# A change to a kernel

A Trainium2 kernel in Tile. Each change is traced through the code before it is run; then its result is given, and at the end why.

## The inputs

From the reference program:

~~~python
D_MODEL = 1024
BATCH = 1
SEQ = 256
DEPTH = 2
GRID_W = 64
CTX_LEN = 256
EPS = 1e-6
N_DIR = 2
D_CONV = D_MODEL // 4
D_MLSTM = D_MODEL // 2
D_LRU = D_MODEL // 4
D_MIX = D_CONV + D_MLSTM + D_LRU
CONV_WIDTH = 31
MLSTM_HEADS = 4
MLSTM_HD = D_MLSTM // MLSTM_HEADS
MLSTM_CHUNK = 128
LRU_HEADS = 4
LRU_BW = D_LRU // LRU_HEADS
LRU_CONV_WIDTH = 4
LRU_C = 8.0
SPLITS = (D_CONV, D_CONV, D_MLSTM, D_MLSTM, D_MLSTM, D_MLSTM,
          N_DIR * MLSTM_HEADS, N_DIR * MLSTM_HEADS, D_LRU, D_LRU)
IN_COLS = sum(SPLITS)
N_GROUPS = 4
EXPERTS_PER_GROUP = 4
N_EXPERTS = N_GROUPS * EXPERTS_PER_GROUP
TOP_K = 2
D_EXPERT = 512
kernel_name = 'hybrid_conv_mlstm_rglru_hmoe_dit'
~~~

The reference program's inputs, by name, type and shape:

~~~text
x: float32 [1, 256, 1024]
c: float32 [1, 1024]
ctx: float32 [1, 256, 1024]
c_ctx: float32 [1024]
w_mod: float32 [2, 1024, 6144]
b_mod: float32 [2, 6144]
norm1_g: float32 [2, 1024]
norm2_g: float32 [2, 1024]
w_in: float32 [2, 1024, 3088]
conv_w: float32 [2, 31, 256]
conv_b: float32 [2, 256]
conv_ln_g: float32 [2, 256]
conv_ln_b: float32 [2, 256]
mlstm_b_i: float32 [2, 2, 4]
mlstm_b_f: float32 [2, 2, 4]
mlstm_norm_g: float32 [2, 512]
lru_conv_w: float32 [2, 2, 4, 256]
lru_conv_b: float32 [2, 2, 256]
lru_w_a: float32 [2, 2, 4, 64, 64]
lru_b_a: float32 [2, 2, 256]
lru_w_x: float32 [2, 2, 4, 64, 64]
lru_b_x: float32 [2, 2, 256]
lru_lambda: float32 [2, 2, 256]
w_out: float32 [2, 1024, 1024]
w_rg: float32 [2, 1024, 4]
b_rg: float32 [2, 4]
w_re: float32 [2, 1024, 16]
b_re: float32 [2, 16]
w_gate: float32 [2, 16, 1024, 512]
w_up: float32 [2, 16, 1024, 512]
w_down: float32 [2, 16, 512, 1024]
final_g: float32 [1024]
~~~

## The kernel

This version passes the check below. Parts that the changes do not touch are left out, as marked.

~~~python
from contextlib import ExitStack
import concourse.bass as bass
import concourse.tile as tile
from concourse import mybir
from concourse._compat import with_exitstack
F32 = mybir.dt.float32
F32R = mybir.dt.float32r
I32 = mybir.dt.int32
AF = mybir.ActivationFunctionType
OP = mybir.AluOpType
AX = mybir.AxisListType
P = 128
D = 1024
KC = 8
NE = 16
EPS = 1e-6
BIG = 1e30
DH = 128
NTAP = 31
C_IDENT, C_MB0, C_MB1, C_TRI0, C_TRI1, C_STRICT, C_IOTA = [128 * i for i in range(7)]
C_MISC = 128 * 7
NCONST = C_MISC + 32
RING = 7
OVER = 6
RING2 = (1, 1)
ORDER = [4 * g + j for j in range(4) for g in (0, 2, 1, 3)]
@with_exitstack
def hybrid_kernel(ctx, tc, x, c, cx, c_ctx, w_mod, b_mod, norm1_g, norm2_g, w_in, conv_w, conv_b, conv_ln_g,
                  conv_ln_b, mlstm_b_i, mlstm_b_f, mlstm_norm_g, lru_conv_w, lru_conv_b, lru_w_a, lru_b_a,
                  lru_w_x, lru_b_x, lru_lambda, w_out, w_rg, b_rg, w_re, b_re, w_gate, w_up, w_down, final_g,
                  consts, out, dbg=None):
    nc = tc.nc
    V, S, G, T = nc.vector, nc.scalar, nc.gpsimd, nc.tensor
    keep = ctx.enter_context(tc.tile_pool(name="keep", bufs=1))
    ring = ctx.enter_context(tc.tile_pool(name="ring", bufs=RING))
    dram = ctx.enter_context(tc.tile_pool(name="dram", bufs=1, space=bass.MemoryType.DRAM))
    box = {}
    def show(name, ap):
        if dbg is not None and name in dbg:
            nc.sync.dma_start(dbg[name], ap)
    Yd = dram.tile([NE, P, D], F32, name="Yd", tag="Yd")
    cnt = [0]
    def bank(shape=(P, 512)):
        cnt[0] += 1
        return box["ps"].tile(list(shape), F32, tag="ps", name=f"ps{cnt[0]}", bufs=box["nps"])
    def kt(shape, dt=F32, name=None, tag=None, bufs=1):
        return keep.tile(list(shape), dt, name=name, tag=tag or name, bufs=bufs)
    blob = kt([P, NCONST], name="blob")
    nc.scalar.dma_start(blob[:, 0:P], consts[:, 0:P])
    ident = blob[:, C_IDENT:C_IDENT + P]
    maskb = [blob[:, C_MB0:C_MB0 + P], blob[:, C_MB1:C_MB1 + P]]
    tri = [blob[:, C_TRI0:C_TRI0 + P], blob[:, C_TRI1:C_TRI1 + P]]
# ... lines 53 to 58 left out
    def halves(a):
        return a[0].rearrange("(i p) d -> p i d", p=P)
    def hload(a, name, tag, pool=None):
        t = (pool or keep).tile([P, 2, D], F32, name=name, tag=tag, bufs=1)
        nc.sync.dma_start(t, halves(a))
        return t
    def pair(tag, name, dt=F32):
        return [kt([P, 4, 512], dt, name=f"{name}{h}", tag=f"{tag}{h}") for h in "ab"]
    ones = kt([P, P], name="ones")
    V.memset(ones, 1.0)
    def rows(a, s, **kw):
        return a.rearrange(s, **kw)
    r1 = "l (k p) -> (l k) p"
    r2 = "l d (k p) -> (l d k) p"
    groups = [
# ... lines 74 to 77 left out
        [("bm1", rows(b_mod[1], "(k p) -> k p", p=P)), ("ba", rows(lru_b_a, r2, p=P)),
         ("bx", rows(lru_b_x, r2, p=P)), ("lam", rows(lru_lambda, r2, p=P)),
         ("lcw", rows(lru_conv_w, "l d j (k p) -> (l d j k) p", p=P))],
        [("cw", rows(conv_w, "l j (k p) -> (l j k) p", p=P))],
    ]
    col = {}
    rtall = kt([P, 4, P], name="rtall", tag="uLa")
    rts = []
    for gi, grp in enumerate(groups):
        rt = rtall[:, gi]
        o = 0
        for name, ap in grp:
# ... lines 90 to 92 left out
            o += n
        rts.append((rt, o))
        if gi == 1:
            nc.scalar.dma_start(blob[:, P:], consts[:, P:])
    def columns(gi):
        rt, o = rts[gi]
        pc = kt([P, o], name=f"pc{gi}")
        ps = bank()
        T.transpose(ps[:, :o], rt[:o, :], ident[:o, :o])
        V.tensor_copy(pc, ps[:, :o])
        for name, _ in groups[gi]:
            _, o0, n = col[name]
            col[name] = pc[:, o0:o0 + n]
    cS = kt([P, KC, 32], name="cS")
    V.memset(cS, 0.0)
    cwh = kt([P, 2 * NTAP * 2], name="cwh")
# ... lines 109 to 111 left out
    def first_columns():
        columns(0)
        S.activation(cS[:, :, 0], col["c"], AF.Silu)
        S.activation(cS[:, :, 1], col["cc"], AF.Silu)
    def other_columns():
        for gi in (1, 2, 3):
            columns(gi)
        V.tensor_scalar(cwh, col["cw"], 0.5, None, op0=OP.mult)
        for name, t in halfs.items():
            V.tensor_scalar(t, col[name], 0.5, None, op0=OP.mult)
# ... lines 122 to 124 left out
        V.tensor_scalar(lt, lam, -1.0, 0.0, op0=OP.mult, op1=OP.max)
        V.scalar_tensor_tensor(lsp, lam, -1.0, lam, op0=OP.mult, op1=OP.min)
        S.activation(lsp, lsp, AF.Exp)
        S.activation(lsp, lsp, AF.Ln, bias=onec)
        V.tensor_tensor(lsp, lsp, lt, op=OP.add)
        V.tensor_scalar(scol, lsp, -4.0, None, op0=OP.mult)
        V.tensor_scalar(snh, lsp, 2.0, None, op0=OP.mult)
    bif, brt = [], []
    for l in range(2):
        t = kt([P, 16], name=f"bif{l}")
        nc.scalar.dma_start(t[:, 0:8], mlstm_b_i[l].rearrange("d h -> (d h)").partition_broadcast(P))
        nc.scalar.dma_start(t[:, 8:16], mlstm_b_f[l].rearrange("d h -> (d h)").partition_broadcast(P))
        bif.append(t)
        t = kt([P, 20], name=f"brt{l}")
        nc.scalar.dma_start(t[:, 0:4], b_rg[l].partition_broadcast(P))
        nc.scalar.dma_start(t[:, 4:20], b_re[l].partition_broadcast(P))
        brt.append(t)
    modc = [kt([P, 48, 2], name=f"modc{l}") for l in range(2)]
    s1 = [kt([P, KC, 2], name=f"s1_{l}") for l in range(2)]
    s2 = [kt([P, KC, 2], name=f"s2_{l}") for l in range(2)]
    wn = [0]
    def wtile(src, shape, pool=None):
        wn[0] += 1
        t = (pool or ring).tile(list(shape), F32, tag="w", name=f"w{wn[0]}")
        nc.sync.dma_start(t, src)
        return t
    def split(eng, hi, lo, raw):
        S.copy(hi, raw)
        eng.tensor_tensor(lo, raw, hi.bitcast(F32), op=OP.subtract)
    def wsplit(w, a):
        raw = wcols(w, a)
        wn[0] += 1
        hi, lo = [ring.tile([P, KC, 256], F32R, tag="w", name=f"w{wn[0]}{p}") for p in "hl"]
        for hf in range(2):
            sl = slice(4 * hf, 4 * hf + 4)
            split((V, G)[hf], hi[:, sl], lo[:, sl], raw[:, sl])
        return hi, lo
    def wcols(w, a, n=256):
        return wtile(w[:, a:a + n].rearrange("(k p) f -> p k f", p=P), [P, KC, n])
    def mod_mm(l, q, tmp):
        ps = bank()
        for hf in range(2):
            w = wcols(w_mod[l], q * 512 + hf * 256)
            for k in range(KC):
                j = k % 4
                T.matmul(ps[32 * j:32 * j + 32, hf * 256:hf * 256 + 256], cS[:, k, :], w[:, k, :],
                         start=(k < 4), stop=(k >= 4))
        mp = tmp.tile([P, 512], F32, tag="t2", name=f"mp{l}_{q}")
        S.copy(mp, ps)
        return mp
    def mod_fin(l, q, mp):
        ps2 = bank([P, 4, P])
        for f in range(4):
            T.transpose(ps2[:, f, :], mp[:, f * P:f * P + P], ident)
        mc = modc[l][:, 4 * q:4 * q + 4, :]
        V.tensor_reduce(mc, ps2.rearrange("p f (j m) -> p f m j", m=32)[:, :, 0:2, :], axis=AX.X, op=OP.add)
        b = col[f"bm{l}"][:, 4 * q:4 * q + 4]
        V.tensor_tensor(mc, mc, b.unsqueeze(2).to_broadcast([P, 4, 2]), op=OP.add)
    def mod_pair(l, q, tmp):
        mod_fin(l, q, mod_mm(l, q, tmp))
    def mod_scale(dst, l, ch, g):
        for m in range(2):
            V.scalar_tensor_tensor(dst[l][:, :, m], modc[l][:, 8 * ch:8 * ch + 8, m], 1.0,
                                   col[g][:, 8 * l:8 * l + 8], op0=OP.add, op1=OP.mult)
    def gate_rows(l, ch, pool, tag, ms, bufs=1):
        g = {}
        for m in ms:
            t = pool.tile([P, D], F32, tag=tag, name=f"gr{l}_{ch}_{m}", bufs=bufs)
            for hf in range(2):
                ps = bank()
                for f in range(4):
                    k = 8 * ch + 4 * hf + f
                    T.transpose(ps[:, f * P:f * P + P], modc[l][:, k, m:m + 1].to_broadcast([P, P]), ident)
                S.copy(t[:, hf * 512:hf * 512 + 512], ps)
            g[m] = t
        return g
    def rstd_of(src, tmp, tag="t4"):
        cnt[0] += 1
        ss = tmp.tile([P, 4], F32, tag="sm", name=f"ss{cnt[0]}")
        junk = tmp.tile([P, D], F32, tag=tag, name=f"jk{cnt[0]}")
        S.activation(junk, src, AF.Square, accum_out=ss[:, 0:1])
        V.tensor_scalar(ss[:, 1:2], ss[:, 0:1], 1.0 / D, EPS, op0=OP.mult, op1=OP.add)
        G.tensor_tensor(ss[:, 2:3], ss[:, 1:2], mhalf[:, 0:1], op=OP.pow)
        return ss[:, 2:3], junk
    def norm_nat(h, tmp, tag="t4"):
        xs = []
        for i in range(2):
            r, xn = rstd_of(h[:, i, :], tmp, tag)
            V.tensor_scalar(xn, h[:, i, :], r, None, op0=OP.mult)
            xs.append(xn)
        return xs
    def norm_T(xs, m, l, sc, ch, dst, lo, c0, perm, tmp):
        for kp in range(4):
            ps = bank([P, 2, 2, P])
            for kk in range(2):
                k = 2 * kp + kk
                for i in range(2):
                    T.transpose(ps[:, kk, i, :], xs[i][:, k * P:k * P + P], ident)
            k2 = slice(2 * (kp % 2), 2 * (kp % 2) + 2)
            d = dst[kp // 2][:, k2, c0:c0 + 256]
            if lo is None:
                raw = d
            else:
                cnt[0] += 1
                raw = tmp.tile([P, 2, 256], F32, "t2", f"un{cnt[0]}")
            for kk in range(2):
                k = 2 * kp + kk
                o = raw[:, kk]
                src = ps[:, kk].rearrange("p i t -> p (i t)")
                if perm:
                    o = o.rearrange("p (w r) -> p r w", r=4)
                    src = src.rearrange("p (r w) -> p r w", r=4)
                if kk == 0:
                    S.activation(o, src, AF.Identity, bias=modc[l][:, 8 * ch + k, m:m + 1],
                                 scale=sc[l][:, k, m:m + 1])
                else:
                    V.tensor_scalar(o, src, sc[l][:, k, m:m + 1], modc[l][:, 8 * ch + k, m:m + 1],
                                    op0=OP.mult, op1=OP.add)
            if lo is not None:
                split(V, d, lo[kp // 2][:, k2, c0:c0 + 256], raw)
    def thin1(w, srcs, nt, tmp, name):
        ps = bank()
        n = nt * P
        for si, src in enumerate(srcs):
            for k in range(KC):
                j = k % 4
                T.matmul(ps[32 * j:32 * j + 32, :n], w[:, k, :], src[k // 4][:, k % 4, :n],
                         start=(si == 0 and k < 4), stop=(si == len(srcs) - 1 and k >= 4))
        sb = tmp.tile([P, 512], F32, tag="t2", name=f"{name}s")
        S.copy(sb[:, :n], ps[:, :n])
        return sb
    def thin2(sb, nt):
        ps2 = bank([P, 4, P])
        for i in range(nt):
            T.transpose(ps2[:, i, :], sb[:, i * P:i * P + P], ident)
        return ps2.rearrange("p i (j m) -> p i m j", m=32)[:, 0:nt]
    def mixer(l, hs, fill):
        last = l == 1
        nseq = 1 if last else 2
        NO = 256 * nseq
        nto = 2 * nseq
        with tc.tile_pool(name=f"mx{l}", bufs=1, reuse_waits="tile") as mx, \
                tc.tile_pool(name=f"mp{l}", bufs=1, space=bass.MemoryType.PSUM, reuse_waits="tile") as mps:
            box["ps"], box["nps"] = mps, 8
            NB = {"t2": 4, "t4": 4, "q4": 6, "sm": 4}
            class tmp:
                @staticmethod
                def tile(shape, dt, tag, name, bufs=None):
                    return mx.tile(list(shape), dt, tag=tag, name=name, bufs=bufs or NB[tag])
            def t4(name, shape):
                return tmp.tile(shape, F32, "t4", f"{name}{l}")
            def q4(name, shape):
                return tmp.tile(shape, F32, "q4", f"{name}{l}")
            def t2(name, shape=(P, 512)):
                return tmp.tile(shape, F32, "t2", f"{name}{l}")
            def sm(name, shape, dt=F32, tag=None):
                return mx.tile(list(shape), dt, name=f"{name}{l}", tag=tag or name)
            def pump(n=1):
                for _ in range(n):
                    late = box.pop("late", None)
                    if fill:
                        box["late"] = fill.pop(0)(tmp)
                    if late:
                        late()
# ... lines 289 to 304 left out
            def U(u, k):
                return u[k // 4][:, k % 4, :]
            def zT(w, c0, n):
                ps = bank()
                hi, lo = w
                j = 0
                for a, b in ((hi, uh), (lo, uh), (hi, ul)):
                    for k in range(KC):
                        T.matmul(ps[:, :n], a[:, k, c0:c0 + P], U(b, k)[:, :n], start=(j == 0), stop=(j == 3 * KC - 1))
                        j += 1
                return ps
            def znat(ws, i):
                ps = bank()
                for hp, (hi, lo) in enumerate(ws):
                    j = 0
                    for a, b in ((hi, uh), (lo, uh), (hi, ul)):
                        for k in range(KC):
                            T.matmul(ps[:, 256 * hp:256 * hp + 256], U(b, k)[:, i * P:i * P + P], a[:, k, :],
                                     start=(j == 0), stop=(j == 3 * KC - 1))
                            j += 1
                return ps
# ... lines 326 to 338 left out
            AB = sm("AB", [P, 4, 64])
# ... lines 340 to 345 left out
            LT = sm("LT", [64, 4])
# ... lines 347 to 354 left out
            def gates1():
                gt["s"] = thin1(w16, [[t.bitcast(F32) for t in u] for u in (uh, ul)], 4, tmp, f"g{l}")
            def gates2():
                pg = thin2(gt["s"], 4)
                V.tensor_reduce(ig, pg[:, :, 0:16, :], axis=AX.X, op=OP.add)
                V.tensor_tensor(ig, ig, bif[l][:, None, :].to_broadcast([P, 4, 16]), op=OP.add)
                V.tensor_scalar(fm, ig[:, :, 8:16], 0.0, None, op0=OP.min)
                V.scalar_tensor_tensor(fe, ig[:, :, 8:16], -1.0, ig[:, :, 8:16], op0=OP.mult, op1=OP.min)
                S.activation(fe, fe, AF.Exp)
                S.activation(fe, fe, AF.Ln, bias=onec)
                for d in range(2):
                    V.tensor_tensor(Lf[:, :, 32 * d:32 * d + 4], fm[:, :, 4 * d:4 * d + 4],
                                    fe[:, :, 4 * d:4 * d + 4], op=OP.subtract)
# ... lines 368 to 381 left out
            def gates4():
                AT = t2("AT", (64, 4, P))
# ... lines 384 to 387 left out
                MT = t2("MT", (64, 4, P))
# ... lines 389 to 400 left out
            def gates5():
                pmn = bank([P, 4, 64])
                for i in range(4):
                    T.transpose(pmn[:, i, :], gt["MT"][:, i, :], ident[:64, :64])
                for d in range(2):
                    V.tensor_copy(Mn[:, :, 4 * d:4 * d + 4], pmn[:, :, 32 * d:32 * d + 4])
                V.tensor_tensor(emt, Mn, Bn, op=OP.add)
                S.activation(emt, emt, AF.Exp, scale=-1.0)
# ... lines 409 to 503 left out
            def st_tile(i):
                pS = bank([P, 4, P])
                for hd in range(4):
                    T.matmul(pS[:, hd, :], kT[:, hd, i * P:i * P + P], qT[:, hd, i * P:i * P + P],
                             start=True, stop=True)
                STs[i] = tmp.tile([P, 4, P], F32, "st", f"st{l}_{i}", 2)
                S.copy(STs[i], pS)
# ... lines 511 to 517 left out
            def chunk_a(n):
# ... lines 519 to 521 left out
                for d in range(2):
# ... lines 523 to 525 left out
                    for hd in range(4):
                        T.transpose(pM[:, hd, :], Mn[:, i, 4 * d + hd:4 * d + hd + 1].to_broadcast([P, P]), ident)
                    e = P - 1 if d == 0 else 0
                    nx = tmp.tile([P, 16], F32, "nx", f"nx{l}_{n}_{d}", 6)
# ... lines 530 to 533 left out
                    if n < 3:
# ... lines 535 to 542 left out
                        for hd in range(4):
                            T.transpose(pk[:, hd, :], kT[:, hd, i * P:i * P + P], ident)
                        for hd in range(4):
                            S.activation(kw[:, hd, :], pk[:, hd, :], AF.Copy, scale=nx[:, 8 + hd:9 + hd])
                    if outp:
                        X = X2_[:, d]
# ... lines 549 to 560 left out
            def chunk_b(n):
                for d in range(2):
                    i, outp, nx, kw, X, qs = ch_[n, d]
                    Cd = Cs[d]
                    if outp:
                        dn = tmp.tile([P, 8], F32, "dn", f"dn{l}_{n}_{d}", 4)
                        nums = []
                        for hp in range(2):
# ... lines 569 to 574 left out
                            V.tensor_copy(dn[:, 2 * hp:2 * hp + 2], pN[:, :, 128])
                            nums.append(pN)
                    if n < 3:
                        for hp in range(2):
# ... lines 579 to 601 left out
            if l == 0:
                z = q4("zero", [P, D])
                G.memset(z, 0.0)
                for e in range(0, NE, 2):
                    for ee in range(2):
                        nc.sync.dma_start(Yd[e + ee, 64:P, :], z[64 * ee:64 * ee + 64, :])
            wvs = [wsplit(w_in[l], 1536 + 256 * hp) for hp in range(2)]
            def v_tile(i):
                ps = znat(wvs, i)
                S.copy(va[:, i, :, 0:P], ps.rearrange("p (h e) -> p h e", h=4))
# ... lines 612 to 618 left out
            v_tile(3)
            pump()
            chunk_b(0)
            v_tile(0)
# ... lines 623 to 626 left out
            v_tile(1)
            pump()
            xnat = t4("xnat", [P, nto, 256])
            bst = sm("bst", [P, 4, 6])
            bag = sm("bag", [P, 4, 4])
            def ln_in():
                for i in range(nto):
                    ps = bank([P, 2, P])
                    for ch in range(2):
                        T.transpose(ps[:, ch, :], acc[:, ch].rearrange("p s t -> p (s t)")[:, i * P:i * P + P], ident)
                    flat = ps.rearrange("p c e -> p (c e)")
                    V.bn_stats(bst[:, i, :], flat)
                    V.bn_aggr(bag[:, i, 0:2], bst[:, i, :])
                    V.tensor_scalar(bag[:, i, 2:3], bag[:, i, 1:2], EPS, None, op0=OP.add)
                    G.tensor_tensor(bag[:, i, 3:4], bag[:, i, 2:3], mhalf[:, 0:1], op=OP.pow)
                    V.tensor_scalar(xnat[:, i, :], flat, bag[:, i, 0:1], bag[:, i, 3:4], op0=OP.subtract, op1=OP.mult)
            def unperm(t, *src):
                if last:
                    return (t.rearrange("p (r w) -> p w r", r=4),
                            *(a.rearrange("p (w r) -> p w r", r=4) for a in src))
                return (t, *src)
            def ln_out():
                for ch in range(2):
                    ps = bank()
                    for i in range(nto):
                        T.transpose(ps[:, i * P:i * P + P], xnat[:, i, ch * P:ch * P + P], ident)
                    ci = slice(2 * l + ch, 2 * l + ch + 1)
                    y, th = t2(f"y{ch}"), t2(f"th{ch}")
                    S.activation(th[:, :NO], ps[:, :NO], AF.Tanh, scale=halfs["lg"][:, ci], bias=halfs["lb"][:, ci])
                    S.activation(y[:, :NO], ps[:, :NO], AF.Identity, scale=halfs["lg"][:, ci], bias=halfs["lb"][:, ci])
                    m = t2(f"mc{ch}")
                    o, a, b = unperm(m[:, :NO], th[:, :NO], y[:, :NO])
                    V.scalar_tensor_tensor(o, a, 1.0, b, op0=OP.add, op1=OP.mult)
# ... lines 660 to 663 left out
            def lru_gate(ch):
                ps = zT(wgl, ch * P, NO)
                g1, g2 = t2(f"g1{ch}"), t2(f"g2{ch}")
                S.copy(g1[:, :NO], ps[:, :NO])
                G.tensor_tensor(g2[:, :NO], g1[:, :NO], g1[:, :NO], op=OP.mult)
                G.tensor_tensor(g2[:, :NO], g2[:, :NO], g1[:, :NO], op=OP.mult)
                V.scalar_tensor_tensor(g2[:, :NO], g2[:, :NO], 0.044715, g1[:, :NO], op0=OP.mult, op1=OP.add)
                S.activation(g2[:, :NO], g2[:, :NO], AF.Tanh, scale=0.7978845608028654)
                V.scalar_tensor_tensor(g1[:, :NO], g2[:, :NO], 1.0, g1[:, :NO], op0=OP.add, op1=OP.mult)
                m = t2(f"ml{ch}")
                o, a, b = unperm(m[:, :NO], rh[:, ch, :], g1[:, :NO])
                V.scalar_tensor_tensor(o, a, 0.5, b, op0=OP.mult, op1=OP.mult)
                split(V, mixOh[:, 2 + ch, :], mixOl[:, 2 + ch, :], m[:, :NO])
# ... lines 677 to 683 left out
            def o_tile(i):
                ps = znat(wos, i)
                ogs[i] = og = t2(f"og{i}")
                S.activation(og, ps, AF.Tanh, scale=0.5)
                V.scalar_tensor_tensor(og, og, 1.0, ngh, op0=OP.add, op1=OP.mult)
            def fin_a(i):
                mst = tmp.tile([P, 4, 6], F32, "mst", f"mst{l}_{i}", 2)
                mag = tmp.tile([P, 4, 4], F32, "mag", f"mag{l}_{i}", 2)
# ... lines 692 to 701 left out
            def fin_b(i):
                ps = bank([P, 4, P])
                for hd in range(4):
                    T.transpose(ps[:, hd, :], hacc[:, i, hd * P:hd * P + P], ident)
                if last:
                    hi, lo = (m.rearrange("p h (r w) -> p h w r", r=4)[:, :, 32 * i:32 * i + 32, :]
                              for m in (mixM[0], mixM[1]))
                    src = ps.rearrange("p h (w r) -> p h w r", r=4)
                    for hd in range(4):
                        split(V, hi[:, hd], lo[:, hd], src[:, hd])
                else:
                    split(V, mixM[0][:, i], mixM[1][:, i], ps)
# ... lines 714 to 718 left out
            else:
                mixM[0] = sm("mixMh", [P, nto, 4, P], F32R, tag="C")
                mixM[1] = kt([P, nto, 4, P], F32R, name=f"mixMl{l}", tag="hl")
            ot = (0, 1) if last else (2, 3, 0, 1)
            for n, i in enumerate(ot):
                o_tile(i)
                fin_a(i)
                if n == 0:
                    ln_out()
                if n > 0:
                    fin_b(ot[n - 1])
            pump(100)
            mod_scale(s2, l, 4, "n2")
            fin_b(ot[-1])
# ... lines 733 to 735 left out
            def MX(p, k, i):
                if 2 <= k < 6:
                    return mixM[p][:, k - 2, i * P:i * P + P] if last else mixM[p][:, i, k - 2, :]
                return (mixOh, mixOl)[p][:, k % 4, i * P:i * P + P]
            def w_o(qd, ip):
# ... lines 741 to 744 left out
                for i in range(2):
                    j = 0
                    for a, p in ((hi, 0), (lo, 0), (hi, 1)):
                        for k in kord:
                            T.matmul(ps[:, i, :], MX(p, k, 2 * ip + i), a[:, k, :], start=(j == 0),
                                     stop=(j == 3 * KC - 1))
                            j += 1
                yt = t2(f"yt{qd}{ip}", (P, 2, 256))
                V.tensor_tensor(yt, ps, gr[ip][:, None, 256 * qd:256 * qd + 256].to_broadcast([P, 2, 256]),
                                op=OP.mult)
# ... lines 755 to 760 left out
            else:
                hs = [hload(x, "hl", "uLa"), hload(cx, "hc", "uLb")]
                for qd, ip in ((0, 1), (1, 1), (0, 0), (1, 0), (2, 1), (2, 0), (3, 1), (3, 0)):
                    w_o(qd, ip)
            for m, h in enumerate(hs):
                show(f"h{m}_a{l}", h)
        return hs
    def moe(l, hs, fill):
        last = l == 1
        NT = 2 if last else 4
        NTOK = NT * P
        with tc.tile_pool(name=f"mo{l}", bufs=1, reuse_waits="tile") as mo, \
                tc.tile_pool(name=f"op{l}", bufs=1, space=bass.MemoryType.PSUM, reuse_waits="tile") as ops:
            box["ps"], box["nps"] = ops, 6
            NB = {"t2": 3, "t4": 2, "gr": NT // 2, "sm": 4, "t8": 2}
            def mt(name, shape, dt=F32, tag=None, bufs=1):
                return mo.tile(list(shape), dt, name=f"{name}{l}", tag=tag or name, bufs=bufs)
            class tmp:
                @staticmethod
                def tile(shape, dt, tag, name, bufs=None):
                    return mo.tile(list(shape), dt, tag=tag, name=name, bufs=bufs or NB[tag])
            ne = [-1]
            slots = ["r"] * RING + ["m"] * RING2[l] + (["hl", "uTa", "uTb"], ["uLa", "uLb", "uTa", "uTb"])[l]
            def ewt(src, shape):
                wn[0] += 1
                ne[0] += 1
                kind = slots[ne[0] % len(slots)]
                if kind == "r":
                    t = ring.tile(list(shape), F32, tag="w", name=f"w{wn[0]}")
                elif kind == "m":
                    t = mo.tile(list(shape), F32, tag="w2", name=f"w{wn[0]}", bufs=RING2[l])
                else:
                    t = kt(shape, name=f"w{wn[0]}", tag=kind)
                nc.sync.dma_start(t, src)
                return t
            vT = pair("uT", f"vT{l}")
            for mm in range(NT // 2 - 1, -1, -1):
                norm_T(norm_nat(hs[mm], tmp, ("t4", "gr")[mm]), mm, l, s2, 3, vT, None, 256 * mm, False, tmp)
            pl = thin2(thin1(box["wr"], [vT], NT, tmp, f"r{l}"), NT)
            lg = mt("lg", [P, NT, 20])
            V.tensor_reduce(lg, pl[:, :, 0:20, :], axis=AX.X, op=OP.add)
            V.tensor_tensor(lg, lg, brt[l][:, None, :].to_broadcast([P, NT, 20]), op=OP.add)
            d4 = desc4[:, None, :].to_broadcast([P, NT, 4])
            def bc(t, n=4):
                return t.unsqueeze(2).to_broadcast([P, NT, n])
            m4 = [mt(f"m4_{j}", [P, NT, 4]) for j in range(6)]
            m1 = [mt(f"m1_{j}", [P, NT]) for j in range(8)]
            def first_max(src, oh, mx_):
                V.tensor_reduce(mx_, src, axis=AX.X, op=OP.max)
                V.tensor_tensor(oh, src, bc(mx_), op=OP.is_ge)
                V.tensor_tensor(oh, oh, d4, op=OP.mult)
                V.tensor_reduce(m1[7], oh, axis=AX.X, op=OP.max)
                V.tensor_tensor(oh, oh, bc(m1[7]), op=OP.is_equal)
# ... lines 814 to 817 left out
            V.tensor_reduce(m1[1], eg, axis=AX.X, op=OP.add)
            e16 = mt("e16", [P, NT, 4, 4])
            for i in range(NT):
                V.tensor_tensor(e16[:, i], lg[:, i, 4:20].rearrange("p (g j) -> p g j", g=4),
# ... lines 822 to 833 left out
            V.tensor_tensor(w2, w1, m1[4], op=OP.mult)
            A1 = mt("A1", [P, NT, 4, 4])
            A2 = mt("A2", [P, NT, 4, 4])
            for i in range(NT):
                for A, oh in ((A1, oh1), (A2, oh2)):
# ... lines 839 to 841 left out
            AA = mt("AA", [P, NT, NE])
            V.tensor_tensor(AA, A1, A2, op=OP.add)
            vh = mt("vh", [P, NT, D], F32R)
            vl = mt("vl", [P, NT, D], F32R)
            for i in range(NT):
                for hf in range(2):
                    ps = bank()
                    for f in range(4):
                        T.transpose(ps[:, f * P:f * P + P], vT[hf][:, f, i * P:i * P + P], ident)
                    sl = slice(512 * hf, 512 * hf + 512)
                    S.copy(vh[:, i, sl], ps)
                    V.tensor_tensor(vl[:, i, sl], ps, vh[:, i, sl].bitcast(F32), op=OP.subtract)
            AAf = AA.rearrange("p i e -> p (i e)")
            pp = bank([P, 2, NT, NE])
            T.matmul(pp[:, 0].rearrange("p i e -> p (i e)"), strict, AAf, start=True, stop=True)
            T.matmul(pp[:, 1].rearrange("p i e -> p (i e)"), ones, AAf, start=True, stop=True)
            run = mt("run", [P, NT, NE])
            pos = mt("pos", [P, NT, NE])
            V.tensor_copy(run[:, 0, :], pp[:, 1, 0, :])
            for i in range(1, NT):
                V.tensor_tensor(run[:, i, :], run[:, i - 1, :], pp[:, 1, i, :], op=OP.add)
            V.tensor_copy(pos[:, 0, :], pp[:, 0, 0, :])
            V.tensor_tensor(pos[:, 1:, :], run[:, 0:NT - 1, :], pp[:, 0, 1:, :], op=OP.add)
            pm1 = mt("pm1", [P, NT, NE])
            V.scalar_tensor_tensor(pm1, pos, 1.0, AA, op0=OP.add, op1=OP.mult)
            cnti = mt("cnti", [P, NE + 1], I32)
            cntf = mt("cntf", [P, NE + 1])
            V.tensor_copy(cntf[:, 0:NE], run[:, NT - 1, :])
            V.tensor_reduce(cntf[:, NE:NE + 1], cntf[:, 0:NE], axis=AX.X, op=OP.max)
            V.tensor_copy(cnti, cntf)
            fits = mt("fits", [P, NT, NE])
            V.tensor_scalar(fits, pos, float(P) - 0.5, None, op0=OP.is_lt)
            row = mt("row", [P, NT, NE])
            V.tensor_tensor(row, pos, fits, op=OP.mult)
            V.tensor_tensor(row, row, ebase[:, None, :].to_broadcast([P, NT, NE]), op=OP.add)
            rowf = mt("rowf", [P, 2, NT])
            rowi = mt("rowi", [P, 2, NT], I32)
            wsel = mt("wsel", [P, 2, NT])
            Wt = mt("Wt", [P, NT, NE])
            wtmp = mt("wtmp", [P, NT, NE])
            for cc, (A, w) in enumerate(((A1, w1), (A2, w2))):
                V.tensor_tensor(wtmp, A, row, op=OP.mult)
                V.tensor_reduce(rowf[:, cc, :], wtmp, axis=AX.X, op=OP.add)
                V.tensor_tensor(wtmp, A, bc(w, NE), op=OP.mult)
                if cc == 0:
                    V.tensor_copy(Wt, wtmp)
# ... lines 888 to 894 left out
            X2 = ops.tile([P, 512], F32, name=f"X2_{l}", tag="X2")
            Y2 = ops.tile([P, 512], F32, name=f"Y2_{l}", tag="Y2")
# ... lines 897 to 899 left out
            def onehot(pr):
                P2 = tmp.tile([P, NT, 256], F32R, "t4", f"P2_{l}_{pr}")
                for j in range(2):
                    e = ORDER[2 * pr + j]
                    for i in range(NT):
                        V.tensor_scalar(P2[:, i, j * P:j * P + P], iota1, pm1[:, i, e:e + 1], None, op0=OP.is_equal)
                XT = tmp.tile([P, KC, 256], F32, "t8", f"XT{l}_{pr}")
                st[pr] = XT, P2
            def gather(pr, cp):
                XT, P2 = st[pr]
                ps = bank([P, 2, 256])
                for cc in range(2):
                    k = 2 * cp + cc
                    n = 0
                    for i in range(NT):
                        for v in (vh, vl):
                            T.matmul(ps[:, cc, :], v[:, i, k * P:k * P + P], P2[:, i, :], start=(n == 0),
                                     stop=(n == 2 * NT - 1))
                            n += 1
                if cp % 2 == 0:
                    S.copy(XT[:, 2 * cp:2 * cp + 2, :], ps)
                else:
                    V.tensor_copy(XT[:, 2 * cp:2 * cp + 2, :], ps)
            def load_w(e):
                ws = [None] * 4
                for hf in range(2):
                    for g, w in enumerate((w_gate, w_up)):
                        ws[2 * g + hf] = ewt(w[l, e, 512 * hf:512 * hf + 512, :].rearrange("(k p) f -> p k f", p=P),
                                             [P, 4, 512])
                for hf in range(2):
                    ws.append(ewt(w_down[l, e, 256 * hf:256 * hf + 256, :].rearrange("(k p) f -> p k f", p=P),
                                  [P, 2, D]))
                return ws
            def gu(x, b, ps, ws):
                XT = st[x // 2][0]
                c0 = (x % 2) * P + (0, 64, 96)[b]
                w, q = (64, 512) if b == 0 else (32, 256)
                o0 = 256 if b == 2 else 0
                for k in range(KC):
                    for t in range(P // w):
                        g, f0 = (t, 0) if b == 0 else (t // 2, 256 * (t % 2))
                        T.matmul(ps[w * t:w * t + w, o0:o0 + q], XT[:, k, c0:c0 + w],
                                 ws[2 * g + k // 4][:, k % 4, f0:f0 + q], start=(k == 0), stop=(k == KC - 1))
            def evac(x, b, ps):
                gs = tmp.tile([P, 512], F32, "t2", f"gs{l}_{x}_{b}")
                S.copy(gs, ps)
                return gs
            def act(x, b, gs):
                pt = bank([P, 4, P])
                for f in range(4):
                    T.transpose(pt[:, f, :], gs[:, f * P:f * P + P], ident)
                sg = tmp.tile([P, 4, 64], F32, "sg", f"sg{l}_{x}_{b}", 2)
                hT = tmp.tile([P, 4, 64], F32, "hT", f"hT{l}_{x}_{b}", 3)
                S.activation(sg, pt[:, :, 0:64], AF.Silu)
                V.tensor_tensor(hT, sg, pt[:, :, 64:128], op=OP.mult)
                return hT
            def down(b, hT, ps, ws):
                w, q = (64, 512) if b == 0 else (32, 256)
                o0 = 256 if b == 2 else 0
                for k in range(4):
                    if b == 0:
                        hk = hT[:, k, :]
                    else:
                        hk = hT[:, 2 * (b - 1) + k % 2, 32 * (k // 2):32 * (k // 2) + 32]
                    for t in range(P // w):
                        T.matmul(ps[w * t:w * t + w, o0:o0 + q], hk, ws[4 + k // 2][:, k % 2, q * t:q * t + q],
                                 start=(k == 0), stop=(k == 3))
            def store(x, b, ps, n_s):
                e = ORDER[x]
                Y = tmp.tile([P, 512], F32, "Y", f"Y{l}_{x}_{b}", 3)
                if b == 0:
                    S.copy(Y, ps)
                    nc.scalar.dma_start(Yd[e, 0:64, :].rearrange("s (h f) -> h s f", f=512), Y)
                else:
                    V.tensor_copy(Y, ps)
                    for c in range(2):
                        s0 = 64 + 32 * c
                        nc.scalar.dma_start(Yd[e, s0:s0 + 32, :].rearrange("s (h f) -> h s f", f=256),
                                            Y[:, 256 * c:256 * c + 256], cond=(n_s > s0))
            def overflow():
                n_any = nc.values_load(cnti[0:1, NE:NE + 1], min_val=0, max_val=NTOK)
                with tc.If(n_any > P):
                    cw = mt("cw", [P, NT, NE + 1])
                    cw2 = mt("cw2", [P, NT, NE])
                    V.memset(cw, 0.0)
                    vT = pair("uT", f"vTo{l}")
                    for i in range(NT):
                        for hf in range(2):
                            vn = tmp.tile([P, 512], F32, "t2", f"vn{i}{hf}")
                            sl = slice(512 * hf, 512 * hf + 512)
                            V.tensor_tensor(vn, vh[:, i, sl].bitcast(F32), vl[:, i, sl].bitcast(F32), op=OP.add)
                            ps = bank([P, 4, P])
                            for f in range(4):
                                T.transpose(ps[:, f, :], vn[:, f * P:f * P + P], ident)
                            V.tensor_copy(vT[hf][:, :, i * P:i * P + P], ps)
                    V.scalar_tensor_tensor(cw[:, :, 0:NE], pm1, float(P) + 0.5, Wt, op0=OP.is_gt, op1=OP.mult)
                    with tc.For_i(0, NE, 1) as ei:
                        def lw(w, a, b, shape):
                            src = w[l][bass.ds(ei, 1), a:b, :].rearrange("o (k p) f -> p (o k) f", p=P)
                            wn[0] += 1
                            t = ring.tile(shape, F32, tag="w", name=f"w{wn[0]}")
                            nc.sync.dma_start(t, src)
                            return t
                        g = [lw(w_gate, 512 * q, 512 * q + 512, [P, 4, 512]) for q in range(2)]
                        u = [lw(w_up, 512 * q, 512 * q + 512, [P, 4, 512]) for q in range(2)]
                        dn = [lw(w_down, 256 * q, 256 * q + 256, [P, 2, D]) for q in range(2)]
                        for i in range(NT):
                            pgu = [bank(), bank()]
                            for w, ps in zip((g, u), pgu):
                                for k in range(KC):
                                    T.matmul(ps, vT[k // 4][:, k % 4, i * P:i * P + P], w[k // 4][:, k % 4, :], start=(k == 0),
                                             stop=(k == KC - 1))
                            fh = mo.tile([P, 512], F32, tag="t2", name=f"fh{i}", bufs=3)
                            S.activation(fh, pgu[0], AF.Silu)
                            V.tensor_tensor(fh, fh, pgu[1], op=OP.mult)
                            V.tensor_scalar(fh, fh, cw[:, i, 0:1], None, op0=OP.mult)
                            pt = bank()
                            for f in range(4):
                                T.transpose(pt[:, f * P:f * P + P], fh[:, f * P:f * P + P], ident)
                            ht = mo.tile([P, 512], F32, tag="t2", name=f"ft{i}", bufs=3)
                            V.tensor_copy(ht, pt)
                            hh = hs[i // 2][:, i % 2, :]
                            for hf in range(2):
                                py = bank()
                                for k in range(4):
                                    T.matmul(py, ht[:, k * P:k * P + P], dn[k // 2][:, k % 2, 512 * hf:512 * hf + 512],
                                             start=(k == 0), stop=(k == 3))
                                yt = mo.tile([P, 512], F32, tag="t2", name=f"fy{i}{hf}", bufs=3)
                                sl = slice(512 * hf, 512 * hf + 512)
                                V.tensor_tensor(yt, py, gr[i // 2][:, sl], op=OP.mult)
                                V.tensor_tensor(hh[:, sl], hh[:, sl], yt, op=OP.add)
                        V.tensor_copy(cw2, cw[:, :, 1:NE + 1])
                        V.tensor_copy(cw[:, :, 0:NE], cw2)
            onehot(0)
            for cp in range(4):
                gather(0, cp)
            for x in range(NE):
                e = ORDER[x]
                ws = load_w(e)
                pr = x // 2 + 1
                more = pr < NE // 2
                if more and x % 2 == 0:
                    onehot(pr)
                n_e = T.value_load(cnti[0:1, e:e + 1], min_val=0, max_val=NTOK)
                n_s = nc.values_load(cnti[0:1, e:e + 1], engines=(mybir.EngineType.Activation,), min_val=0,
                                     max_val=NTOK)
                pa = bank()
                gu(x, 0, pa, ws)
                ga = evac(x, 0, pa)
                with tc.If(n_e > 64):
                    gu(x, 1, X2, ws)
                    with tc.If(n_e > 96):
                        gu(x, 2, X2, ws)
                gb = evac(x, 1, X2)
                if more:
                    gather(pr, 2 * (x % 2))
                hA = act(x, 0, ga)
                hB = act(x, 1, gb)
                if more:
                    gather(pr, 2 * (x % 2) + 1)
                py = bank()
                down(0, hA, py, ws)
                store(x, 0, py, n_s)
                with tc.If(n_e > 64):
                    down(1, hB, Y2, ws)
                    with tc.If(n_e > 96):
                        down(2, hB, Y2, ws)
                store(x, 1, Y2, n_s)
                if x == OVER:
                    gr = gate_rows(l, 5, mo, "gr", (0,) if last else (0, 1), NT // 2)
                    overflow()
            Yf = Yd.rearrange("e s d -> (e s) d")
            while fill:
                pend = fill.pop(0)(tmp)
                pend()
            ys = []
            for i in range(NT):
                y = tmp.tile([P, 2, D], F32, "t8", f"yl{l}_{i}") if i < 2 else \
                    kt([P, 2, D], name=f"yl{l}_{i}", tag=f"uT{'ab'[i - 2]}")
                ys.append(y)
                for cc in range(2):
                    G.indirect_dma_start(out=y[:, cc, :], out_offset=None, in_=Yf,
                                         in_offset=bass.IndirectOffsetOnAxis(ap=rowi[:, cc, i:i + 1], axis=0),
                                         bounds_check=NE * P - 1, oob_is_err=False)
            hn = [hs[0]] if last else [kt([P, 2, D], name="hn", tag="hl"), hs[1]]
            for i in range(NT):
                h, y = hs[i // 2][:, i % 2, :], ys[i]
                S.activation(y[:, 0, :], y[:, 0, :], AF.Copy, scale=wsel[:, 0, i:i + 1])
                for hf in range(2):
                    sl = slice(512 * hf, 512 * hf + 512)
                    V.scalar_tensor_tensor(y[:, 0, sl], y[:, 1, sl], wsel[:, 1, i:i + 1], y[:, 0, sl],
                                           op0=OP.mult, op1=OP.add)
                    V.tensor_tensor(y[:, 0, sl], y[:, 0, sl], gr[i // 2][:, sl], op=OP.mult)
                    G.tensor_tensor(hn[i // 2][:, i % 2, sl], h[:, sl], y[:, 0, sl], op=OP.add)
            hs = hn
            for mm, h in enumerate(hs):
                show(f"h{mm}_b{l}", h)
            if last:
                fg = tmp.tile([P, D], F32, "t4", "fg")
# ... lines 1099 to 1104 left out
    def mod_late(l, q, tmp):
        mp = mod_mm(l, q, tmp)
        def fin():
            mod_fin(l, q, mp)
            if (l, q) == (1, 3):
                mod_scale(s1, 1, 1, "n1")
        return fin
# ... lines 1112 to 1117 left out
_INS = ['x', 'c', 'ctx', 'c_ctx', 'w_mod', 'b_mod', 'norm1_g', 'norm2_g', 'w_in', 'conv_w', 'conv_b', 'conv_ln_g',
        'conv_ln_b', 'mlstm_b_i', 'mlstm_b_f', 'mlstm_norm_g', 'lru_conv_w', 'lru_conv_b', 'lru_w_a', 'lru_b_a',
        'lru_w_x', 'lru_b_x', 'lru_lambda', 'w_out', 'w_rg', 'b_rg', 'w_re', 'b_re', 'w_gate', 'w_up', 'w_down',
        'final_g']
_OUTS = [((1, 256, 1024), 'float32')]
# ... lines 1123 to 1139 left out
def kernel(**inputs):
# ... lines 1141 to 1147 left out
    for name in _INS + ['consts']:
        a = _constants() if name == 'consts' else _np.ascontiguousarray(inputs[name])
        arrays[f"in_{name}_dram"] = a
        args.append(nc.dram_tensor(f"in_{name}_dram", a.shape, _mybir.dt.from_np(a.dtype), kind="ExternalInput").ap())
    for i, (shape, dtype) in enumerate(_OUTS):
        dt = _mybir.dt.from_np(_np.dtype(dtype))
        args.append(nc.dram_tensor(f"out_{i}_dram", shape, dt, kind="ExternalOutput").ap())
    with _tile.TileContext(nc) as tc:
        hybrid_kernel(tc, *args)
    r = _run(nc, [arrays], core_ids=[0])
    got = tuple(r.results[0][f"out_{i}_dram"] for i in range(len(_OUTS)))
    return got[0]
~~~

## The check

Each version is built for the chip and then run in the instruction-level simulator with its race detector on. The run must end, and the outputs must be finite and agree with the reference within bounds. A version can fail by a data race, a semaphore race, a deadlock, NaN or inf, wrong values, a read of memory that it has not written, or a refusal by the build. The simulator fills memory that was never written with NaN and refuses most reads of bytes that still belong to an earlier tile. Tile gives a tile its slot at its first write; tiles of one tag take their slots in the order in which the code first writes them, while other ready work may be reordered; a deadlock over slots is found when the kernel is built.

## Change 1, to the kernel above

~~~diff
--- before.py
+++ after.py
@@ -21,7 +21,7 @@
 C_MISC = 128 * 7
 NCONST = C_MISC + 32
 RING = 7
-OVER = 6
+OVER = 2
 RING2 = (1, 1)
 ORDER = [4 * g + j for j in range(4) for g in (0, 2, 1, 3)]
 @with_exitstack
@@ -780,7 +780,10 @@
                 def tile(shape, dt, tag, name, bufs=None):
                     return mo.tile(list(shape), dt, tag=tag, name=name, bufs=bufs or NB[tag])
             ne = [-1]
-            slots = ["r"] * RING + ["m"] * RING2[l] + (["hl", "uTa", "uTb"], ["uLa", "uLb", "uTa", "uTb"])[l]
+            slots = ["m"] * RING2[l] + (["hl", "uTa", "uTb"], ["uLa", "uLb", "uTa", "uTb"])[l]
+            n_r = 6 * (OVER + 1) % (len(slots) + RING)
+            assert n_r <= RING
+            slots = ["r"] * n_r + slots + ["r"] * (RING - n_r)
             def ewt(src, shape):
                 wn[0] += 1
                 ne[0] += 1
@@ -793,10 +796,20 @@
                     t = kt(shape, name=f"w{wn[0]}", tag=kind)
                 nc.sync.dma_start(t, src)
                 return t
+            def pump(n=1):
+                for _ in range(n):
+                    late = box.pop("late", None)
+                    if fill:
+                        box["late"] = fill.pop(0)(tmp)
+                    if late:
+                        late()
+            pump(2)
             vT = pair("uT", f"vT{l}")
             for mm in range(NT // 2 - 1, -1, -1):
                 norm_T(norm_nat(hs[mm], tmp, ("t4", "gr")[mm]), mm, l, s2, 3, vT, None, 256 * mm, False, tmp)
-            pl = thin2(thin1(box["wr"], [vT], NT, tmp, f"r{l}"), NT)
+            rs = thin1(box["wr"], [vT], NT, tmp, f"r{l}")
+            pump()
+            pl = thin2(rs, NT)
             lg = mt("lg", [P, NT, 20])
             V.tensor_reduce(lg, pl[:, :, 0:20, :], axis=AX.X, op=OP.add)
             V.tensor_tensor(lg, lg, brt[l][:, None, :].to_broadcast([P, NT, 20]), op=OP.add)
@@ -851,6 +864,7 @@
                     sl = slice(512 * hf, 512 * hf + 512)
                     S.copy(vh[:, i, sl], ps)
                     V.tensor_tensor(vl[:, i, sl], ps, vh[:, i, sl].bitcast(F32), op=OP.subtract)
+            pump(2)
             AAf = AA.rearrange("p i e -> p (i e)")
             pp = bank([P, 2, NT, NE])
             T.matmul(pp[:, 0].rearrange("p i e -> p (i e)"), strict, AAf, start=True, stop=True)
@@ -920,16 +934,22 @@
                     S.copy(XT[:, 2 * cp:2 * cp + 2, :], ps)
                 else:
                     V.tensor_copy(XT[:, 2 * cp:2 * cp + 2, :], ps)
-            def load_w(e):
-                ws = [None] * 4
-                for hf in range(2):
-                    for g, w in enumerate((w_gate, w_up)):
-                        ws[2 * g + hf] = ewt(w[l, e, 512 * hf:512 * hf + 512, :].rearrange("(k p) f -> p k f", p=P),
-                                             [P, 4, 512])
-                for hf in range(2):
-                    ws.append(ewt(w_down[l, e, 256 * hf:256 * hf + 256, :].rearrange("(k p) f -> p k f", p=P),
-                                  [P, 2, D]))
-                return ws
+            wt = []
+            def ahead(done, less=0):
+                while len(wt) < min(6 * NE, 6 * done + len(slots) - less):
+                    x, j = divmod(len(wt), 6)
+                    e = ORDER[x]
+                    if j < 4:
+                        w, hf = (w_gate, w_up)[j % 2], j // 2
+                        src = w[l, e, 512 * hf:512 * hf + 512, :].rearrange("(k p) f -> p k f", p=P)
+                        wt.append(ewt(src, [P, 4, 512]))
+                    else:
+                        hf = j - 4
+                        src = w_down[l, e, 256 * hf:256 * hf + 256, :].rearrange("(k p) f -> p k f", p=P)
+                        wt.append(ewt(src, [P, 2, D]))
+            def load_w(x):
+                g0, u0, g1, u1, d0, d1 = wt[6 * x:6 * x + 6]
+                return [g0, g1, u0, u1, d0, d1]
             def gu(x, b, ps, ws):
                 XT = st[x // 2][0]
                 c0 = (x % 2) * P + (0, 64, 96)[b]
@@ -979,19 +999,10 @@
             def overflow():
                 n_any = nc.values_load(cnti[0:1, NE:NE + 1], min_val=0, max_val=NTOK)
                 with tc.If(n_any > P):
-                    cw = mt("cw", [P, NT, NE + 1])
+                    cw = ring.tile([P, NT, NE + 1], F32, tag="w", name=f"cw{l}")
                     cw2 = mt("cw2", [P, NT, NE])
                     V.memset(cw, 0.0)
-                    vT = pair("uT", f"vTo{l}")
-                    for i in range(NT):
-                        for hf in range(2):
-                            vn = tmp.tile([P, 512], F32, "t2", f"vn{i}{hf}")
-                            sl = slice(512 * hf, 512 * hf + 512)
-                            V.tensor_tensor(vn, vh[:, i, sl].bitcast(F32), vl[:, i, sl].bitcast(F32), op=OP.add)
-                            ps = bank([P, 4, P])
-                            for f in range(4):
-                                T.transpose(ps[:, f, :], vn[:, f * P:f * P + P], ident)
-                            V.tensor_copy(vT[hf][:, :, i * P:i * P + P], ps)
+                    vT = tmp.tile([P, KC, P], F32, "t4", f"vTo{l}")
                     V.scalar_tensor_tensor(cw[:, :, 0:NE], pm1, float(P) + 0.5, Wt, op0=OP.is_gt, op1=OP.mult)
                     with tc.For_i(0, NE, 1) as ei:
                         def lw(w, a, b, shape):
@@ -1004,10 +1015,18 @@
                         u = [lw(w_up, 512 * q, 512 * q + 512, [P, 4, 512]) for q in range(2)]
                         dn = [lw(w_down, 256 * q, 256 * q + 256, [P, 2, D]) for q in range(2)]
                         for i in range(NT):
+                            for hf in range(2):
+                                vn = tmp.tile([P, 512], F32, "t2", f"vn{i}{hf}")
+                                sl = slice(512 * hf, 512 * hf + 512)
+                                V.tensor_tensor(vn, vh[:, i, sl].bitcast(F32), vl[:, i, sl].bitcast(F32), op=OP.add)
+                                ps = bank([P, 4, P])
+                                for f in range(4):
+                                    T.transpose(ps[:, f, :], vn[:, f * P:f * P + P], ident)
+                                V.tensor_copy(vT[:, 4 * hf:4 * hf + 4, :], ps)
                             pgu = [bank(), bank()]
                             for w, ps in zip((g, u), pgu):
                                 for k in range(KC):
-                                    T.matmul(ps, vT[k // 4][:, k % 4, i * P:i * P + P], w[k // 4][:, k % 4, :], start=(k == 0),
+                                    T.matmul(ps, vT[:, k, :], w[k // 4][:, k % 4, :], start=(k == 0),
                                              stop=(k == KC - 1))
                             fh = mo.tile([P, 512], F32, tag="t2", name=f"fh{i}", bufs=3)
                             S.activation(fh, pgu[0], AF.Silu)
@@ -1030,12 +1049,13 @@
                                 V.tensor_tensor(hh[:, sl], hh[:, sl], yt, op=OP.add)
                         V.tensor_copy(cw2, cw[:, :, 1:NE + 1])
                         V.tensor_copy(cw[:, :, 0:NE], cw2)
+            ahead(0)
             onehot(0)
             for cp in range(4):
                 gather(0, cp)
             for x in range(NE):
                 e = ORDER[x]
-                ws = load_w(e)
+                ws = load_w(x)
                 pr = x // 2 + 1
                 more = pr < NE // 2
                 if more and x % 2 == 0:
@@ -1065,13 +1085,12 @@
                     with tc.If(n_e > 96):
                         down(2, hB, Y2, ws)
                 store(x, 1, Y2, n_s)
+                ahead(x + 1, RING+4 if x == OVER else 0)
                 if x == OVER:
                     gr = gate_rows(l, 5, mo, "gr", (0,) if last else (0, 1), NT // 2)
                     overflow()
+                    ahead(x + 1)
             Yf = Yd.rearrange("e s d -> (e s) d")
-            while fill:
-                pend = fill.pop(0)(tmp)
-                pend()
             ys = []
             for i in range(NT):
                 y = tmp.tile([P, 2, D], F32, "t8", f"yl{l}_{i}") if i < 2 else \
~~~

### Trace

1. Hunks in order.
- `OVER` 6 to 2: `overflow()` follows expert x=2.
- `slots` is rotated by `n_r`; tags "w" (7 bufs), "w2" (1), "hl", "uLa/b", "uTa/b".
- A new `pump` in `moe`; five pumps replace the trailing `while fill`. Touches "t2" (3 bufs), "w", "ps", `box["late"]`.
- `ahead` prefetches into list `wt`; `load_w(x)` slices six entries.
- `overflow`: `cw` moves to tag "w"; `vT` becomes one "t4" tile [P,8,128], rebuilt per token tile inside `For_i`.
- Main loop: `ahead(0)`, `load_w(x)`, `ahead(x + 1, RING+4 if x == OVER else 0)`, then `ahead(x + 1)` after `overflow()`.

2. Rotation. Layer 0: the base list is m, hl, uTa, uTb (4). `n_r` = 18 % 11 = 7, so the assert holds and the list is r×7, m, hl, uTa, uTb, length 11. Layer 1: the base list has 5 entries, `n_r` = 18 % 12 = 6, and the list is r×6, m, uLa, uLb, uTa, uTb, r, length 12. Both keep seven "r" entries.

3. Order of `wt`. j=0..3 gives gate/0, up/0, gate/1, up/1, because `w = (w_gate, w_up)[j % 2], hf = j // 2`. `load_w` returns `[g0, g1, u0, u1, d0, d1]`, which matches `ws[2 * g + k // 4]` and `ws[4 + k // 2]`. The mapping is unchanged.

4. Does `ahead` reuse a slot whose reader comes later in the code? Tile n needs the slot of tile n − len(slots) or another free slot of its tag. The bound `6 * done + len(slots)` means the displaced tile is below 6·done and belongs to a finished expert. In layer 0, `ahead(0)` issues tiles 0..10, `ahead(1)` up to 16, `ahead(2)` up to 22. Tile 9 and 10 take uTa and uTb; the readers of the router `vT` (thin1, the `vh` transposes) all precede `ahead(0)`. The last trip is capped at 96. No cycle arises on these trips.

5. Trip x=2, `less` = 11.
- Layer 0: bound 18 + 11 − 11 = 18, while `len(wt)` is already 23, so nothing is issued. The held tiles are 18..22; 18 % 11 = 7, so their kinds are m, hl, uTa, uTb, and tile 22 % 11 = 0 is "r".
- Layer 1: `ahead(2)` reached 12 + 12 = 24; the bound is 18 + 12 − 11 = 19, nothing issued. Tiles 18..23 map to indices 6..11: m, uLa, uLb, uTa, uTb, r.
In both layers exactly one "w" slot is held across `overflow()` by a prefetched tile (22 or 23), whose reader is `down` of expert x=3, after the `If`. The count is the same as with `less` = RING: layer 0 would give 22 < 23, layer 1 23 < 24. The `+4` therefore changes nothing.

6. Is the prefetched tile surely in its slot? Tiles of one tag are first written in code order. The DMA into tile 22 (layer 0) is written before `V.memset(cw, 0.0)` and before the `lw` loads, so it takes its slot first. That leaves 7 − 1 = 6 "w" slots for the block.

7. Demand on "w" inside `overflow()`.
- `cw`: first written by `V.memset(cw, 0.0)` before the loop, read at `cw[:, i, 0:1]` for each i, and rewritten at the end by `V.tensor_copy(cw[:, :, 0:NE], cw2)`. It is live through the whole `For_i`: one slot.
- `g` (2), `u` (2), `dn` (2): loaded at the top of the body in the order g0, g1, u0, u1, dn0, dn1. Each is read for every i in `range(NT)`.
The total is 1 + 6 = 7 against 6 free, or 8 live tiles on a tag of 7.

8. Can one of the seven release early? dn1 is the last to be written and needs a slot. Tile 22 is released only after expert 3, outside the block. `cw` is released only after the loop. g0, g1, u0, u1 are released after their matmuls of the last i (3 in layer 0, 1 in layer 1); dn0 after the last `py`. So the question is whether the gate matmuls of the last i can run without dn1. The `py` matmuls of i=0 read `dn[k // 2]` with k=2,3, which is dn1. The Trainium skill, "PSUM — Partial Sum Buffer", states that matmuls start and complete in program order on TensorE, but the builder may reorder ready work before emitting, so the data dependences have to be followed.

9. Dependences from i=0 to i=NT−1 without dn1. Tag "t2" has 3 slots, first written in code order: vn00, vn01, fh0, ft0, fy00, fy01, vn10, and so on. `fy00` is first written by `V.tensor_tensor(yt, py, gr[i // 2][:, sl], op=OP.mult)`, which needs `py` complete, which needs dn1. `vn10` carries the same tag and is written after `fy00` and `fy01` in the code, so it cannot be written earlier. The transposes of `vn10` feed `vT` for i=1, and the gate and up matmuls of i=1 read that `vT`. The chain closes: dn1 needs a release of g0; g0 needs the last i's matmuls; they need `vn10`; `vn10` follows `fy00`; `fy00` needs dn1. The cycle holds for NT=4 and NT=2, and it does not depend on `n_any`, because both arms are scheduled when the kernel is built.

10. Comparison with the passing code. With `OVER` = 6 there, `load_w` loaded only the current expert, so no "w" tile was held across the block, and `cw` lived in pool `mo`. Demand was 6 of 7. The change adds both the held tile and `cw`, taking it to 8.

11. Pumps. With items a, b, c, d, the five pumps run: a; b and fin a; c and fin b; d and fin c; fin d. Four items drain fully; a fifth would leave its `fin` in `box["late"]`. The length of `fill` is set in lines left out, so this is not decided here. "t2" use: at `rs = thin1(...)` mp_b and `rs` are live; the next pump adds mp_c as the third; fin b and `thin2` then release two. Three slots suffice.

12. New `vT` on "t4" (2 slots, 8·128·4 = 4096 bytes per partition, the same as P2 at NT=4: 4·256·4). P2 of pair 2 is made at x=2 and read by `gather` at x=3, holding one slot; P2 of pair 1 finished at x=1. One slot is free for `vT`. All eight k slices are written by the two `tensor_copy` calls before the matmuls read `vT[:, k, :]`. The copy is VectorE from PSUM to SBUF, a legal pair.

13. `gr` moves to x=2. Tag "gr" was last used by `norm_nat` for mm=1, whose readers finish in `norm_T`. `modc[l]` chunk 5 of the current layer comes from lines left out; if it is a fill item, the pumps precede this read.

14. Weighing. The slot cycle of steps 5 to 9 follows from printed lines alone, in both layers, on every schedule, and a deadlock over slots is found at build, before any run-time fault such as an unfinished `late`. The change needs no more space, since `cw` leaves `mo` and `vT` fits "t4". The forecast is a deadlock on tag "w" inside `overflow()`.

Verdict before the run: it deadlocks (chance of passing: 6 in 100).

### Result

The version deadlocked.

~~~text
DeadlockException: Deadlock detected!
Tile w100_4646 (needed by I-4647, InstDMACopy from kernel.py::797) is waiting for a slot of tag 'w2' of pool 'mo0' (bufs=1); all of that tag's slots are held by w83_3878.
Tile w101_4648 (needed by I-4649, InstDMACopy from kernel.py::797) is waiting for a slot of tag 'hl' of pool 'keep' (bufs=1); all of that tag's slots are held by w84_3880.
Tile w102_4650 (needed by I-4651, InstDMACopy from kernel.py::797) is waiting for a slot of tag 'uTa' of pool 'keep' (bufs=1); all of that tag's slots are held by w85_3882.
Tile w103_4652 (needed by I-4653, InstDMACopy from kernel.py::797) is waiting for a slot of tag 'uTb' of pool 'keep' (bufs=1); all of that tag's slots are held by w86_3884.
Tile cw0_4149 (needed by I-4148, BassTileConditionalBlock from kernel.py::1001) is waiting for a slot of tag 'w' of pool 'ring' (bufs=7); only 1 of that tag's slots is held (by w87_3886), but this control-flow block can't start until as many are free as its body uses.
If the tiles on a line above must be live at the same time, raise bufs= for their tag or give some of them another tag.
  line 1174, in kernel: with _tile.TileContext(nc) as tc:
~~~

## Trying a fix

Steps 5 to 7 found it: `w87` is tile 22, the one held slot of tag 'w' (bufs=7), and the block of `cw0` uses seven. The `w100` to `w103` lines merely wait behind it. The `cw` line is the fault; returning it to `mo` keeps every prefetch.

~~~diff
--- before.py
+++ after.py
@@ -1000,5 +1000,5 @@
                 n_any = nc.values_load(cnti[0:1, NE:NE + 1], min_val=0, max_val=NTOK)
                 with tc.If(n_any > P):
-                    cw = ring.tile([P, NT, NE + 1], F32, tag="w", name=f"cw{l}")
+                    cw = mt("cw", [P, NT, NE + 1])
                     cw2 = mt("cw2", [P, NT, NE])
                     V.memset(cw, 0.0)
~~~

The block then uses six slots of "w", and the single prefetched tile holds the seventh, in both layers. `cw` adds back 272 bytes per partition in `mo0` and 136 in `mo1` before padding, which the passing kernel also held, and the change adds no new tag there. Remaining risks are the length of `fill`, whose lines are left out and which might leave a `late` unfinished, and the one free "t4" slot for `vT`. Chance of passing: 85 in 100.

The patched version passed the check.

The pass bears the cause out: with `cw` back in `mo`, the block finds its six "w" slots free. The patch cures the fault for the check, not run on a chip. It gives up only the move of `cw` onto the ring, at 272 and 136 bytes per partition. Issuing one tile fewer in the `ahead` call after x=1 would also fit the counts, untried, and would give up one prefetch.

## Why change 1 failed

The rule comes from the message: for tiles first written in its body, a control-flow block cannot start until as many slots of a tag are free as its body uses. A tile that is held across the block and read only after it therefore counts against `bufs`. Before the change `cw` was in `mo`, and no weight tile of tag "w" was held across the block, so the six `lw` tiles met seven free slots.

On a chip. The build stops while the instructions are being ordered, so no program exists and nothing reaches a chip.

On a chip. The build stops while the instructions are being ordered, so no program exists and nothing reaches a chip.

The trace in hindsight. The forecast was right. Steps 5 to 7 decided it, and the message names the holder they predicted.

Step 8 is false in "the question is whether the gate matmuls of the last i can run without dn1": the block never starts, so an early release inside it decides nothing. The cycle of step 9, carried into step 14, is therefore not the reported one; the reported wait is that of `cw0` at block entry. Step 13's "Tag "gr" was last used by `norm_nat` for mm=1" holds only in layer 0: in layer 1 that loop runs mm=0 alone, on "t4".

Steps 11 and 13 rested on left-out lines; the patched version keeps those pumps and the place of `gr`, and its pass shows that neither does harm in the simulator. It does not show how long `fill` is.

To carry over. When a change prefetches tiles across a control-flow block or moves a tile of its body onto a shared tag, add the tag's slots that stay held until after the block to the slots the body uses and compare the sum with `bufs`.
